# A change to a kernel

A Trainium2 kernel in raw Bass. Each change is traced through the code before it is run; then its result is given, and at the end why.

## The inputs

From the reference program:

~~~python
D_MODEL = 1024
BATCH = 1
SEQ = 256
DEPTH = 2
HEAD_DIM = 64
N_HEADS = D_MODEL // HEAD_DIM
SB_HEADS = N_HEADS // 4
DIL_HEADS = N_HEADS - SB_HEADS
DIL_PATTERNS = ((128, 1), (512, 4), (2048, 16))
DIL_GROUP_HEADS = DIL_HEADS // len(DIL_PATTERNS)
OUT_WIDTH = (SB_HEADS + DIL_GROUP_HEADS) * HEAD_DIM
BLOCK = 128
N_BUCKETS = 32
MAX_DISTANCE = 2048
D_FF = 2816
RWKV_HEAD = 64
RWKV_HEADS = D_MODEL // RWKV_HEAD
D_DECAY_LORA = 64
D_AAA_LORA = 64
D_GATE_LORA = 160
NORM_EPS = 1e-6
GN_EPS = 64e-5
NEG_INF = -1e30
N_EVEN = (DEPTH + 1) // 2
N_ODD = DEPTH // 2
GRID_W = 64
CTX_LEN = 256
Q_BLOCK = 128
ROPE_THETA = 10000.0
EPS = 1e-6
N_MOD = 6
N_BRANCH = 3
CONV_DIM = 512
CONV_WIDTH = 31
MLA_HEADS = 8
MLA_Q_RANK = 384
MLA_KV_RANK = 256
MLA_NOPE = 64
MLA_ROPE = 32
MLA_V = 64
MLA_QK = MLA_NOPE + MLA_ROPE
GQA_HEADS = 8
GQA_KV_HEADS = 2
GQA_HEAD_DIM = 64
GQA_GROUP = GQA_HEADS // GQA_KV_HEADS
FFN_CONV_WIDTH = 3
MLA_SCALE = MLA_QK ** -0.5
def setup_inputs(seed=0):
    out = dict(first_inputs(seed))
    for name, value in second_inputs(seed + 1).items():
        if name != "x":
            out[name + "_2"] = value
    return out
def setup_inputs(seed=0):
    import zlib
    import numpy as np
    out = dict(_drawn_inputs(seed))
    spreads = {}
    factors = {'attn_q_norm': 7.578,
     'attn_k_norm': 7.41,
     'rw_w1': 8.0,
     'rw_w2': 8.0,
     'rw_a1': 3.104,
     'rw_a2': 3.08,
     'rw_kk': 5.546,
     'rw_lnx_g': 2.925,
     'rw_lnx_b': 8.0,
     'ctx_2': 4.494,
     'b_mod_2': 5.698,
     'g_norm1_2': 8.0,
     'g_norm2_2': 3.517,
     'b_gate_2': 8.0,
     'conv_dw_b_2': 8.0,
     'conv_ln_g_2': 8.0,
     'conv_ln_b_2': 8.0,
     'g_q_a_2': 8.0,
     'w_q_b_2': 3.815,
     'g_kv_a_2': 8.0,
     'g_mla_q_2': 8.0,
     'g_mla_k_2': 8.0,
     'g_gqa_q_2': 8.0,
     'g_gqa_k_2': 8.0,
     'ffn_dw_b_2': 8.0}
    for name, (base, spread) in spreads.items():
        noise = np.random.default_rng([zlib.crc32(name.encode()), seed]).standard_normal(out[name].shape)
        drawn = base * np.exp(spread * noise) if base else spread * noise
        out[name] = __import__('jax').numpy.asarray(drawn.astype(out[name].dtype))
    for name, factor in factors.items():
        out[name] = (out[name] * factor).astype(out[name].dtype)
    return out
~~~

## The kernel

This version passes the check below. Parts that the changes do not touch are left out, as marked.

~~~python
from contextlib import ExitStack
import concourse.bass as bass
import concourse.mybir as mybir
import numpy as np
F32 = mybir.dt.float32
F32R = mybir.dt.float32r
BF16 = mybir.dt.bfloat16
ALU = mybir.AluOpType
ACT = mybir.ActivationFunctionType
AX_X = mybir.AxisListType.X
P = 128
D = 1024
KT = D // P
S = 256
NT = S // P
HD = 64
# ... lines 17 to 21 left out
SB_HEADS, DIL_HEADS, GROUP = 4, 12, 4
SCALE = HD ** -0.5
RW_HEADS = 16
DECAY = float(np.exp(-0.5))
CONV, TAPS = 512, 31
QR, KVR = 384, 256
# ... lines 28 to 34 stand in the diff
MOD_FFNS = 4
MOD_ROUNDS = MOD_GROUPS // MOD_FFNS
QUARTERS = 4
RING = 3
BLOCKS = 16
TILE = BLOCKS * P
# ... lines 41 to 65 left out
def t5_bucket(dist):
    if dist < 16:
        return dist
    large = 16 + int(np.float32(np.log(np.float32(dist) / np.float32(16))) / np.float32(np.log(2048 / 16)) * np.float32(16))
    return min(large, 31)
def constants():
    i = np.arange(P)
    c = np.zeros((P, NC), np.float32)
    put = lambda name, a: c.__setitem__((slice(None), slice(CCOL[name], CCOL[name] + a.shape[1])), a)
# ... lines 75 to 77 left out
    columns = np.zeros((P, 62))
    columns[np.arange(P), 14 + i // HD] = 1
    columns[np.arange(P), 46 + i // HD] = 1
    put("head_columns", columns)
    put("both_rows", ((i[:, None] % 32 == i[None, 0:16]) & (i[:, None] < ROOTS)).astype(np.float32))
    put("head_ones", (i[:, None] // HD == i[None] // HD).astype(np.float32))
    put("upto", (i[:, None] <= i[None]).astype(np.float32))
    put("above", (i[:, None] < i[None]).astype(np.float32))
    n = SMALL
    put("small_above", (i[:, None] % n < np.arange(n)[None]).astype(np.float32))
    above = (i[:, None] < i[None]).astype(np.float32)
    keep = np.concatenate([above, np.ones((P, P), np.float32), above], 1)
    sb = np.concatenate([keep, np.where(keep > 0, 0, NEG), (i[:, None] >= i[None])], 1).astype(np.float32)
    one_hot = np.zeros((32, TOEP), np.float32)
    mask = np.zeros((DIL_HEADS, TOEP), np.float32)
# ... lines 93 to 99 left out
    return c, sb, one_hot, mask
def rope_constants():
    def tables(dim):
        nf = dim // 4
        inv = (1.0 / (np.float32(10000.0) ** (np.arange(nf, dtype=np.float32) / np.float32(nf)))).astype(np.float32)
        t = np.arange(S)
# ... lines 106 to 126 stand in the diff
STREAM_H_AT = 29440
ARENA = STREAM_H_AT + KT * S
HALF = TILE // 2
MOVING, STATIONARY = 128, 352
ROOTS = 48
class Link:
    def __init__(self, eng, sem):
        self.eng, self.sem, self.n, self.loop = eng, sem, 0, 0
    def mark(self, ins):
        ins.then_inc(self.sem, 1)
        self.n += 1
    def wait(self):
        self.eng.wait_ge(self.sem, self.loop + self.n)
    def __call__(self, ins):
        self.mark(ins)
# ... lines 142 to 159 left out
def build(nc, d, out, ffn_tiles, stream_tiles):
    tiles = d["weights"].shape[0]
    ctx = ExitStack()
    with ctx:
        def sb(name, cols, dt=F32, parts=P):
            return ctx.enter_context(nc.sbuf_tensor(name, [parts, cols], dt))
# ... lines 166 to 186 left out
        arena = sb("arena", ARENA)
        def parts(name, at, *shape):
            return nc.alloc_sbuf_tensor_at(name, [P, *shape], F32R, offset=arena_at + 4 * at)
        act_parts = parts("act_parts", 0, 2, 2, 2 * S)
        stream_high = parts("stream_high", STREAM_H_AT, KT, S)
        stream_low = nc.alloc_sbuf_tensor_at("stream_low", [P, KT, S], F32R, offset=h_at)
        w_parts = parts("w_parts", SPLIT_AT, 2, 2, TILE)
        h_parts = parts("h_parts", H_PARTS_AT, 2, KT, S)
        normed_parts = nc.alloc_sbuf_tensor_at("normed_parts", [P, 2, KT, S], F32R, offset=half_at + (MOVING - STATIONARY) % 512)
        latent_parts = [parts("latent_high", 25088, 4, S), parts("latent_low", 26112, 4, S)]
        grouped_parts = [parts("grouped_high", 27264, 4, S), parts("grouped_low", 28288, 4, S)]
        conv_parts = [parts("conv_high", 20992, 4, S), parts("conv_low", 22016, 4, S)]
        branch_parts = [parts("branch_high", 27264, KT, S), parts("branch_low", STREAM_H_AT, KT, S)]
        ps = ctx.enter_context(nc.psum_tensor("ps", [P, 8, 512], F32))
# ... lines 201 to 205 left out
        def carve(at, *shape, parts=P):
            n = int(np.prod(shape))
            v = arena[0:parts, at:at + n]
            if len(shape) == 2:
                v = v.rearrange("p (a b) -> p a b", a=shape[0])
            if len(shape) == 3:
                v = v.rearrange("p (a b c) -> p a b c", a=shape[0], b=shape[1])
            return v
        sq = carve(0, KT, S)
# ... lines 215 to 228 left out
        merged_parts = [parts("merged_high", 14336, 4, S), parts("merged_low", 10240, 4, S)]
        flipped = carve(22912, DIL_HEADS, S)
        one_hot = carve(0, TOEP, parts=32)
        dmask = carve(384, TOEP, parts=DIL_HEADS)
        drow = carve(768, 384, parts=DIL_HEADS)
        rel = carve(1152, DIL_HEADS, parts=32)
# ... lines 235 to 267 left out
        T_first = [carve(16384 + 1024 * c, RW_HEADS, HD, parts=HD) for c in range(NT)]
# ... lines 269 to 287 left out
        spread = [parts("spread_table", 2048, D)[0:ROOTS, :], parts("spread_ones", 20480, D)[0:ROOTS, :]]
        y = h
        y_parts = [parts("y_high_home", 4096, KT, S), parts("y_low_home", 6144, KT, S)]
# ... lines 291 to 294 left out
        gp = [carve(4096 + 1032 * i, 4, S + 2) for i in range(2)]
        tc = [carve(6160 + 1024 * i, 4, S) for i in range(2)]
        cx = carve(8400, KT, S)
        mod = [vec[:, VCOL["mod"] + 96 * l:VCOL["mod"] + 96 * l + 96].rearrange("p (m c) -> p m c", c=2) for l in range(DEPTH)]
        gain_mod = carve(10448, KT)
# ... lines 300 to 307 stand in the diff
        v_g = carve(18408, 2 * NT, P)
        gates = carve(18944, 24, S)
        q_m = carve(25088, MH, S)
        q_g = carve(27136, 4, S)
        qa = carve(28160, 3, S)
        kva = carve(28928, 2, S)
        branches = carve(5240, KT, S)
        glu = carve(2048, 4, S + TAPS - 1)
# ... lines 316 to 321 stand in the diff
        std_m = carve(6264, MH, S)
        den_of = carve(8312, MH + GH, NT)
        prob = carve(5240, 2, 2, 512)
        pT = [carve(7288, 2 * NT, S), glu_gate, carve(0, 2 * NT, S), carve(1024, 2 * NT, S)]
        weighed = carve(STREAM_H_AT, 4, S)
# ... lines 327 to 329 left out
        STREAMS = [dict(i=0, x=cx, cond=1, layer=0, slot=0, rope=False, full=True, ready="c_ready", need=0),
                   dict(i=1, x=x[:], cond=0, layer=0, slot=S, rope=True, full=True, ready="x_ready", need=6),
                   dict(i=2, x=cx, cond=1, layer=1, slot=0, rope=False, full=False, ready="c_ready", need=2),
                   dict(i=3, x=x[:], cond=0, layer=1, slot=S, rope=True, full=True, ready="x_ready", need=8)]
        NORMS = {0: 6, 1: 8, 2: 10, 3: 11}
        FULL = {0: 0, 1: 1, 3: 2}
# ... lines 336 to 352 left out
        NAMES = """freed const_loaded x_loaded gate_scaled normed_high normed_low squares_added zero_set act_step dve_step pool_step
            sq_ready ss_ready std_ready h_ready x_ready gate_ready up_ready gate_used act_ready last_act down_done bank_done h_scaled
            mm_ready mm_evac proj_ready side_in bias_mm bias_row bias_out bias_ready flip_ready flip_used
            v_ready v_evac qk_sq qk_normed mixed_high mixed_low sb_z sb_abs sb_log sb_sp sb_neg sb_cum sb_arg sb_w sb_o merged_ready
            dl_s dl_max dl_e dl_p dl_t dl_pt dl_o out_done
            kept_h mix_ready rw_pow rw_decay rw_factor rw_factors rw_sq table_ss table_sqrt table_inverse table_spread rw_r_out rw_rk rw_side bonus_sum bonus_done
# ... lines 359 to 365 stand in the diff
        @block.sync
        def _(sp):
            sp.dma_start(x[:], d["x"].rearrange("p (k t) -> p k t", k=KT)).then_inc(s["x_loaded"], 16)
            sp.dma_start(vec[:], d["vec"]).then_inc(s["x_loaded"], 16)
            for t in range(2):
# ... lines 371 to 390 left out
            def behind_halves(t):
                split = t["halves"]
                both = lambda tile: 2 * tile in split and 2 * tile + 1 in split
# ... lines 394 to 406 left out
                refill(t["tile"] + again, upto - again, s["half_low"], t["half"] + split.index(2 * again) + 2, 2)
# ... lines 408 to 422 left out
        def _(pool):
            nc.gpsimd.memset(zero_row[:], 0.0).then_inc(s["zero_set"], 1)
            def ffn(n):
                if n == 0:
                    pool.wait_ge(s["const_loaded"], 16)
                if n == MOD_FFNS - 1:
                    pool.wait_ge(s["y_ready"], 1)
                    pool.dma_start(cx.rearrange("p k t -> p (k t)"), d["ctx"]).then_inc(s["side_in"], 16)
                    pool.dma_start(rope, d["rope"]).then_inc(s["side_in"], 16)
                if n:
                    pool.wait_ge(s["x_ready"], (0, 2, 3, 5)[n] * QUARTERS)
                for c in range(2):
                    pool.dma_start(cond_row[c], d["cond"][:, c * D:(c + 1) * D].broadcast_to((P, D))).then_inc(s["cond_in"], 16)
# ... lines 436 to 465 left out
            ffn(3)
            def gated_channels(t):
                edge = TAPS // 2
                pool.wait_ge(s["mm_evac"], t["mm"] + 11)
                link.mark(nc.gpsimd.memset(glu[:, :, 0:edge], 0.0))
# ... lines 471 to 479 stand in the diff
            mm_n = [0]
            def warm(bank, count, cols=S):
                for _ in range(count):
                    pe.matmul(ps[:, bank, 0:cols], C("ones"), const[:, 0:cols], start=True, stop=True)
            def norm(n, bank=4, squares=norm_sq):
# ... lines 485 to 514 left out
            def ffn(n, h_need, ahead=None):
# ... lines 516 to 595 left out
                def down(t, i, buf, j, last=False):
# ... lines 597 to 601 left out
                    for r, m in order:
# ... lines 603 to 607 left out
                        cols = slice(r * S, (r + 1) * S)
# ... lines 609 to 646 left out
                else:
                    if ahead is not None:
                        norm(ahead, 3, sq)
# ... lines 650 to 701 left out
            def split_pairs(count):
                for _ in range(count):
                    split_one((0, 1))
# ... lines 705 to 882 left out
            def rwkv():
                mm0 = mm_n[0]
                rows = [slice(0, HD), slice(HD, P)]
# ... lines 886 to 889 left out
                def done():
# ... lines 891 to 1190 left out
            def one(widths, kt, rhs):
                pe.wait_ge(s["mm_evac"], mm_n[0] - 3)
                for m, rows in widths:
                    for k in range(kt):
                        mm = pe.matmul(ps[rows, mm_n[0] % 4, m * S:(m + 1) * S], w.take()[:, 0:rows.stop - rows.start], rhs(k),
# ... lines 1196 to 1199 left out
            left = {0: (s["x_ready"], 6 * QUARTERS), 1: (s["c_ready"], 2 * QUARTERS), 2: (s["x_ready"], 8 * QUARTERS), 3: (s["mk_std"], 3)}
            def latent_key_sums(t):
                pe.wait_ge(s["mk_sq"], t["i"] + 1)
                for b in range(4):
                    mm = pe.matmul(ps[0:QK, 4 + b, :], C("ones")[0:QK, 0:QK], sq[0:QK, 2 * b:2 * b + 2, :].rearrange("p a b -> p (a b)"),
                                   start=True, stop=True)
                mm.then_inc(s["mk_ss"], 1)
            def stream(t):
                i, full, slot = t["i"], t["full"], t["slot"]
                flat = lambda v: v.rearrange("p a b -> p (a b)")
# ... lines 1210 to 1212 left out
                if full:
                    split_one((0, 1))
                    split_one((0, 1))
                    split_pairs(2)
# ... lines 1217 to 1220 left out
                if full:
                    split_pairs(2)
# ... lines 1223 to 1230 left out
                for k in range(2):
                    mm = pe.matmul(ps[:, 4, 0:S], C("ones"), sq[:, k, :], start=(k == 0), stop=(k == 1))
                key_ss = pe.matmul(ps[:, 7, 0:S], C("head_ones"), sq_g[:, 4, :], start=True, stop=True)
                if full:
                    def query_sums(at):
                        if at < 6:
                            tt, k = at // 3, at % 3
                            pe.matmul(ps[:, 5, tt:tt + 1], halves_of(sq[:, 2 + k, :], tt), C("ones", 1), start=(k == 0), stop=(k == 2))
                        elif at < 14:
                            b, tt = (at - 6) // 2, at % 2
                            to = 2 + 4 * b + tt
                            mm = pe.matmul(ps[:, 5, to:to + 3:2], halves_of(sq_g[:, b, :], tt), C("head_ones")[:, 0:P:HD], start=True, stop=True)
# ... lines 1243 to 1245 left out
                    split_pairs(1)
                    for p in range(MH // 2):
                        one([(0, slice(0, QK)), (1, slice(0, QK))], 3, lambda k: qa[:, k, :])
# ... lines 1249 to 1251 left out
                pe.wait_ge(s["in_normed"], 2 * i + 1)
# ... lines 1253 to 1272 left out
                gates_at = lambda: split_pairs(2)
                if full:
                    n = FULL[i]
                    pe.wait_ge(s["mq_sq"], n + 1)
                    def head_sums(at):
                        mm = pe.matmul(ps[:, 6, at:at + 1], halves_of(sq[0:QK, at // 2, :], at % 2), C("ones", 1)[0:QK], start=True, stop=True)
                        if at == 2 * MH - 1:
                            mm.then_inc(s["mq_ss"], 1)
                    split_one((0, 1), among=head_sums)
                    split_pairs(1)
# ... lines 1283 to 1309 stand in the diff
                    if j < MH:
                        return q_m[0:QK, j, :], k_m[0:QK, j, 0:keys], j // 2, j % 2
                    b, half = (j - MH) // 2, (j - MH) % 2
                    r = slice(half * HD, (half + 1) * HD)
                    return q_g[r, b, :], k_g[r, 0:keys], b, half
                two_banks = lambda j: 2 * ((j + 2) % 3)
                def scores(j):
                    q, k, _, _ = head(j)
                    if j >= 3:
                        pe.wait_ge(s["at_pt"], base + j - 2)
                    if j == MH + 2:
                        pe.wait_ge(s["at_norm"], 5 * n + 2)
                    for tt in range(NT):
                        mm = pe.matmul(ps[:, two_banks(j) + tt, 0:keys], q[:, tt * P:(tt + 1) * P], k, start=True, stop=True)
                    mm.then_inc(s["at_s"], 1)
                def shares(group, pair):
                    pe.wait_ge(s["at_norm"], 5 * n + 2 * group + 1)
                    pe.wait_ge(s["at_pt"], base + (MH, HEADS - 2)[group])
                    for tt in range(NT):
                        for b in range(4):
                            to = (b % 2) * S + tt * P
                            mm = pe.transpose(ps[:, pair + b // 2, to:to + P], flat(shared[:, tt, 2 * b:2 * b + 2, :]), C("ident"))
                    mm.then_inc(s["at_s"], 1)
                def turn(j):
                    pe.wait_ge(s["at_e"], base + j + 1)
# ... lines 1335 to 1338 left out
                    mm.then_inc(s["at_t"], 1)
                def weigh(j, part):
                    pe.wait_ge(s["at_pt"], base + j + 2)
# ... lines 1342 to 1345 left out
                    for c in part:
                        for i in (j, j + 1):
# ... lines 1348 to 1351 left out
                            if c == keys // P - 1:
                                mm.then_inc(s["at_o"], 1)
# ... lines 1354 to 1364 left out
                pe.wait_ge(s["roped"], n + 1)
# ... lines 1366 to 1386 left out
                pe.wait_ge(s["at_norm"], 5 * n + 4)
                def channel_sums(behind):
# ... lines 1389 to 1393 left out
                    if behind == 2:
                        pe.wait_ge(s["glu_sq"], n + 1)
                        for k in range(4):
                            mm = pe.matmul(ps[:, 5, 0:S], C("ones"), sq[:, k, :], start=(k == 0), stop=(k == 3))
# ... lines 1398 to 1458 left out
        def _(actv):
# ... lines 1460 to 1462 left out
            def squares(src, need, into):
                count = need[1]
                for p in range(QUARTERS):
# ... lines 1466 to 1469 left out
                    a(into[:, 2 * p:2 * p + 2, :], src[:, 2 * p:2 * p + 2, :], ACT.Square).then_inc(s["sq_ready"], 1)
# ... lines 1471 to 1473 left out
            def norm(n, src, need):
                squares(src, need, norm_sq)
# ... lines 1476 to 1552 left out
            def copy_pairs(dsts, func=ACT.Copy):
                for dst in dsts:
                    actv.wait_ge(s["mm_ready"], mm_n[0] + 1)
                    a(dst, ps[:, mm_n[0] % 4, :].rearrange("p (m t) -> p m t", m=2), func).then_inc(s["mm_evac"], 1)
# ... lines 1557 to 1568 left out
            def attention():
# ... lines 1570 to 1582 left out
                def take_bias(b):
                    actv.wait_ge(s["flip_ready"], b + 1)
                    rows = ps[:, 2 + b % 2, :].rearrange("p (n w) -> p n w", n=2)
                    a(bias[:, 2 * b:2 * b + 2, P:SBW], rows, ACT.Copy)
                    a(bias[:, 2 * b:2 * b + 2, 0:P], rows[:, :, P:S], ACT.Copy).then_inc(s["flip_used"], 1)
# ... lines 1588 to 1593 left out
                def turned(j):
# ... lines 1595 to 1646 left out
            def rwkv(h_need):
                mm0 = mm_n[0]
                def evac(dst, func, bias=0.0, last=True, rows=P, m=None, incs=1):
                    actv.wait_ge(s["mm_ready"], mm_n[0] + 1)
                    src = ps[0:rows, mm_n[0] % 4, :]
                    src = src.rearrange("p (m t) -> p m t", m=2) if m is None else src[:, m * S:(m + 1) * S]
# ... lines 1653 to 1663 left out
                def keys(p):
                    at = (2 if p == 0 else 10 + p) + mm0
                    actv.wait_ge(s["mm_ready"], at + 1)
                    for m in (2 * p, 2 * p + 1):
                        src = ps[:, at % 4, (m % 2) * S:(m % 2 + 1) * S]
# ... lines 1669 to 1729 left out
                for i, dst in enumerate((k_tok, b_tok)):
                    a(dst, ps[:, 4 + 2 * i:6 + 2 * i, :].rearrange("p b t -> p (b t)"), ACT.Copy).then_inc(s["rw_turned"], 1)
# ... lines 1732 to 1812 left out
            def conv_ffn(n, t):
                base, at = n * FPAIRS, (n - 4) * FPAIRS
                high, _ = splitter(n)
                def step(j, buf, i, t, first=False):
                    def side_out(side, need, done):
                        actv.wait_ge(s[need], base + j + 1)
                        a(gp[buf][:, 2 * side:2 * side + 2, 1:S + 1], ps[:, 2 * buf + side, :].rearrange("p (m t) -> p m t", m=2),
                          ACT.Copy).then_inc(s[done], 1)
# ... lines 1821 to 1855 left out
            def stream(t):
                i, full, slot, l = t["i"], t["full"], t["slot"], t["layer"]
                def evac(dst, func=ACT.Copy, bias=0.0, last=True, rows=slice(0, P), cols=slice(0, 512), fold=2, square=None, squared=None, gain=None):
                    ahead(t)
                    actv.wait_ge(s["mm_ready"], mm_n[0] + 1)
                    src = ps[rows, mm_n[0] % 4, cols]
                    if fold:
                        src = src.rearrange("p (m t) -> p m t", m=fold)
# ... lines 1864 to 1889 left out
                if i == 3:
                    actv.wait_ge(s["mk_normed"], 3)
# ... lines 1892 to 1934 left out
                if full:
                    n = FULL[i]
                    high_halves(t, 24)
                    actv.wait_ge(s["mq_ss"], n + 1)
                actv.wait_ge(s["mm_evac"], mm_n[0])
                a(sq[0:QK], k_m[0:QK, :, slot:slot + S], ACT.Square).then_inc(s["mk_sq"], 1)
                if not full:
                    high_halves(STREAMS[3], 4)
                if full:
                    merge_gates(0, 2)
                    actv.wait_ge(s["q_summed"], n + 1)
                    a(q_scale, q_sum[:, 0:2 * HEADS], ACT.Sqrt)
                actv.wait_ge(s["in_normed"], 2 * i + 2)
                actv.wait_ge(s["mk_ss"], i + 1)
                root(std_flat, sums, QK).then_inc(s["mk_std"], 1)
# ... lines 1950 to 1957 left out
                def spread_shares(group, pair):
                    actv.wait_ge(s["at_s"], 18 * n + (11, 18)[group])
                    a(weighed, ps[:, pair:pair + 2, :].rearrange("p b (m t) -> p (b m) t", m=2), ACT.Copy).then_inc(s["at_norm"], 1)
                def exponentials(j):
                    actv.wait_ge(s["at_max"], base + j + 1)
                    if j >= 2:
                        actv.wait_ge(s["at_t"], base + j - 1)
# ... lines 1965 to 1967 left out
                    ins.then_inc(s["at_e"], 1)
# ... lines 1969 to 1972 left out
                for j in range(HEADS):
                    actv.wait_ge(s["at_t"], base + j + 1)
                    if j >= 4:
                        actv.wait_ge(s["at_o"], base + j - 3)
                    a(pT[j % 4][:, 0:keys // P, :], ps[:, two_banks(j):two_banks(j) + keys // S, :].rearrange("p b (c t) -> p (b c) t", c=2), ACT.Copy)\
                        .then_inc(s["at_pt"], 1)
# ... lines 1979 to 1988 left out
                actv.wait_ge(s["at_norm"], 5 * n + 5)
# ... lines 1990 to 2030 left out
        def _(dve):
# ... lines 2032 to 2224 left out
            def spread_table(i):
                rows = C("both_rows", RW_HEADS)[0:ROOTS].unsqueeze(2).broadcast_to((ROOTS, RW_HEADS, HD))
                link.mark(nc.vector.tensor_copy(spread[i].rearrange("p (n c) -> p n c", n=RW_HEADS), rows))
            def attention():
# ... lines 2229 to 2231 left out
                flat = lambda v: v.rearrange("p a b -> p (a b)")
# ... lines 2233 to 2319 left out
            def rwkv(mm0):
                flat = lambda v: v.rearrange("p a b -> p (a b)")
                wide = lambda name: C(name).unsqueeze(1).broadcast_to((P, 4, P))
                rows = [slice(0, HD), slice(HD, P)]
                pair = lambda v, p: flat(v[:, 2 * p:2 * p + 2, :])
                parts = lambda v, n: v.rearrange("p (n t) -> p n t", n=n)
# ... lines 2326 to 2373 left out
                tt(cum, cum, mid.unsqueeze(2).broadcast_to((P, 2 * KT, P + 1)), ALU.subtract).then_inc(s["rw_pow"], 1)
# ... lines 2375 to 2452 left out
                def solution(c):
                    for g in range(2):
                        dve.wait_ge(s["top_C"], 4 * c + 2 + g + 1)
                        nc.vector.tensor_copy(Tt[c][0:HD, 8 * g:8 * g + 8, HD:P], parts(ps[0:HD, 6 + g, :], 8)).then_inc(s["top_T"], 1)
# ... lines 2457 to 2459 left out
                def outputs(c, g):
                    dve.wait_ge(s["rw_y"], 2 * c + g + 1)
                    nc.vector.tensor_copy(y[:, 4 * g:4 * g + 4, c * P:(c + 1) * P], parts(ps[:, g, :], 4)).then_inc(s["rw_ys"], 1)
# ... lines 2463 to 2540 left out
            def conv_ffn(n, t):
# ... lines 2542 to 2547 left out
                def step(j, buf, i, t, first=False):
                    def taps(side):
                        for tap, q in [(tap, 2 * side + m) for tap in range(3) for m in range(2)]:
                            f = (22 if q < 2 else 0) + 2 * j + q % 2
                            src = gp[buf][:, q, tap:tap + S]
                            if tap == 0:
                                link.mark(ts(tc[buf][:, q, :], src, col(f + w_at), col(f + b_at), ALU.mult, ALU.add))
                                continue
                            dve.wait_ge(link.sem, link.loop + link.n - 1 + (q % 2 if tap == 2 else 0))
                            ins = stt(out=tc[buf][:, q, :], in0=src, scalar=col(f + w_at + 44 * tap), in1=tc[buf][:, q, :],
                                      op0=ALU.mult, op1=ALU.add)
                            if tap == 1:
                                link.mark(ins)
# ... lines 2561 to 2591 left out
                def last_step():
                    j = FPAIRS - 1
                    def channel(q):
                        f, src = (22 if q < 2 else 0) + 2 * j + q % 2, lambda tap: gp[0][:, q, tap:tap + S]
                        link(ts(tc[0][:, q, :], src(0), col(f + w_at), col(f + b_at), ALU.mult, ALU.add))
                        link(stt(out=tc[0][:, q, :], in0=src(1), scalar=col(f + w_at + 44), in1=tc[0][:, q, :], op0=ALU.mult, op1=ALU.add))
                        stt(out=tc[0][:, q, :], in0=src(2), scalar=col(f + w_at + 88), in1=tc[0][:, q, :], op0=ALU.mult, op1=ALU.add)\
# ... lines 2599 to 2604 left out
                    for r in range(2):
                        channel(2 + r)
                        cols = slice(r * S, (r + 1) * S)
# ... lines 2608 to 2633 left out
            def gain_ahead(t):
                stream_gain(t)
                for k in range(KT):
                    link.mark(ts(scaled_x[:, k, :], t["x"][:, k, :], gain_mod[:, k:k + 1], None, ALU.mult))
            def open_ahead(t):
# ... lines 2639 to 2641 left out
                for q in range(QUARTERS):
                    ks = slice(2 * q, 2 * q + 2)
                    tt(h[:, ks, :], scaled_x[:, ks, :], rstd[:, 1:2, 0:S].broadcast_to((P, 2, S)), ALU.mult).then_inc(s["h_scaled"], 1)
                shifted_low(t["layer"], t["cond"], 0, stream_high, stream_low, "stream_h_high", t["i"] + 1, "stream_h_low")
                lows(t, 2)
            def stream(t, mm):
                i, full, slot, l = t["i"], t["full"], t["slot"], t["layer"]
                flat = lambda v: v.rearrange("p a b -> p (a b)")
                key = k_g[:, slot:slot + S]
# ... lines 2651 to 2653 left out
                if full:
                    dve.wait_ge(s["in_ss"], i + 1)
                    rank, grouped = q_sum[:, 2 * HEADS:2 * HEADS + 2], q_sum[:, 2 * MH:2 * HEADS]
                    link.mark(ts(rank, ps[:, 5, 0:2], QK * NORM_EPS / QR, QK * NORM_EPS * NORM_EPS, ALU.mult, ALU.add))
                    link.mark(ts(grouped, ps[:, 5, 2:2 + 2 * GH], HD * NORM_EPS, None, ALU.add))
# ... lines 2659 to 2663 left out
                ins.then_inc(s["in_normed"], 1)
# ... lines 2665 to 2667 left out
                scale(key, V("g_gqa_k", l), stds[:, 1, :]).then_inc(s["in_normed"], 1)
                qf, kf = flat(q_m[0:QK]), k_m[0:QK, :, slot:slot + S]
                def depthwise_conv(blocks, taps=range(TAPS)):
                    for tap in taps:
                        for b in blocks:
                            wt, src = V("conv_w", (TAPS * l + tap) * 4 + b), glu[:, b, tap:tap + S]
                            if tap == 0:
                                link.mark(ts(conv[:, b, :], src, wt, V("conv_b", 4 * l + b), ALU.mult, ALU.add))
                                continue
                            dve.wait_ge(link.sem, link.n - len(blocks) + 1 + (blocks.index(b) if tap == TAPS - 1 else 0))
                            ins = stt(out=conv[:, b, :], in0=src, scalar=wt, in1=conv[:, b, :], op0=ALU.mult, op1=ALU.add)
                            if tap == TAPS - 1:
                                ins.then_inc(s["glu_in"], 1)
                            else:
                                link.mark(ins)
                if full:
                    n = FULL[i]
# ... lines 2685 to 2692 left out
                    dve.wait_ge(s["mq_ss"], n + 1)
                    by_head = lambda v: v.rearrange("p (j t) -> p j t", t=NT)
                    tt(by_head(q_sum[:, 0:2 * MH]), by_head(ps[:, 6, 0:2 * MH]), rank.unsqueeze(1).broadcast_to((P, MH, NT)), ALU.add)\
                        .then_inc(s["q_summed"], 1)
# ... lines 2697 to 2701 left out
                dve.wait_ge(s["mk_std"], i + 1)
                def key_reciprocals(heads):
                    for j in heads:
                        link.mark(nc.vector.reciprocal(std_m[0:QK, j, :], std_m[0:QK, j, :]))
                        if full:
                            lows(t, 27 + j)
                        else:
                            lows(STREAMS[i + 1], 5 + j)
                def scale_keys():
                    link.wait()
                    scale(kf, V("g_mla_k", l)[0:QK], std_m[0:QK]).then_inc(s["mk_normed"], 1)
                if full:
                    link.mark(nc.vector.reciprocal(q_scale, q_scale))
                if not t["rope"]:
                    key_reciprocals(range(MH))
                    scale_keys()
                    if not full:
                        return
                    for tap in range(23, TAPS):
# ... lines 2721 to 2757 stand in the diff
                two_banks = lambda j: 2 * ((j + 2) % 3)
                def row_max(j):
                    dve.wait_ge(s["at_s"], 18 * n + j + (j >= MH + 2) + 1)
                    m = nmax[:, j % 4, :]
                    link(nc.vector.tensor_reduce(m, ps[:, two_banks(j):two_banks(j) + 2, 0:keys], AX_X, ALU.max))
                    stt(out=m, in0=m, scalar=-1.0, in1=q_scale[:, 2 * j:2 * j + 2], op0=ALU.mult, op1=ALU.mult).then_inc(s["at_max"], 1)
                def low_part(number, into, whole, ms=slice(0, 4)):
# ... lines 2765 to 2767 left out
                def inverse_sums(group):
                    dve.wait_ge(s["at_e"], base + MH * group + MH)
                    of = den_of[:, MH * group:MH * group + MH, :]
                    link(nc.vector.reciprocal(of, of))
                    nc.vector.tensor_copy(shared, of.rearrange("p i t -> p t i").unsqueeze(3).broadcast_to((P, NT, MH, HD))).then_inc(s["at_norm"], 1)
                def weighed_heads(group):
                    dve.wait_ge(s["at_o"], base + MH * group + MH)
                    dve.wait_ge(s["at_norm"], 5 * n + 2 * group + 2)
                    tt(weighed, attended, weighed, ALU.mult).then_inc(s[("part_high", "at_norm")[group]], 1)
# ... lines 2777 to 2780 left out
                for j in range(HEADS):
# ... lines 2782 to 2791 left out
                    if t["rope"] and j < MH:
# ... lines 2793 to 2795 left out
                    elif t["rope"] and j < HEADS - 3:
                        depthwise_conv((3,), range(11 + 4 * (j - MH), 15 + 4 * (j - MH)))
                    elif not t["rope"] and j != 3 and j < HEADS - 3:
# ... lines 2799 to 2803 left out
                for b in range(4):
                    link.mark(stt(out=conv[:, b, :], in0=ps[:, 4, 0:S], scalar=-1.0 / CONV, in1=conv[:, b, :], op0=ALU.mult, op1=ALU.add))
                link.wait()
                tt(flat(sq[:, 0:4, :]), flat(conv), flat(conv), ALU.mult).then_inc(s["glu_sq"], 1)
                lows(t, 48)
                low_part(2, grouped_parts, weighed)
                pair_of = lambda p: slice(2 * p, 2 * p + 2)
                for at_b, b in enumerate((1, 2, 0)):
                    for p in range(4):
                        at = mm + 31 + 4 * at_b + p
                        dve.wait_ge(s["mm_ready"], at + 1)
                        g, o = flat(gates[:, 8 * b + 2 * p:8 * b + 2 * p + 2, :]), flat(branches[:, 2 * p:2 * p + 2, :])
                        if at_b == 0:
                            tt(o, ps[:, at % 4, :], g, ALU.mult).then_inc(s["mm_evac"], 1)
                        else:
                            tt(g, ps[:, at % 4, :], g, ALU.mult).then_inc(s["mm_evac"], 1)
                            dve.wait_ge(s["mm_evac"], at + 1)
                            if at_b == 1:
                                link.mark(tt(o, o, g, ALU.add))
# ... lines 2823 to 2829 left out
                        if at_b == 0 and p == 3:
                            dve.wait_ge(s["glu_std"], n + 1)
                            link(nc.vector.reciprocal(rstd[:, 0, 0:S], std[:, 0, 0:S]))
                            tt(conv, conv, rstd[:, 0, 0:S].unsqueeze(1).broadcast_to((P, 4, S)), ALU.mult).then_inc(s["glu_norm"], 1)
# ... lines 2834 to 2859 left out
def blocks_of(m, by="m"):
    k, n = m.shape
# ... lines 2862 to 2874 left out
def stream_blocks(a, l, full):
    cuts, at = {}, 0
    for name, width in (("value", CONV), ("gate", CONV), ("qa", QR), ("kva", KVR), ("kr", ROPE), ("gq", GH * HD), ("gk", GKV * HD),
# ... lines 2878 to 2882 left out
    cuts["kr"] = np.pad(cuts["kr"], ((0, 0), (NOPE, P - QK)))
    q_b = a["w_q_b_2"][l].reshape(QR, MH, QK)
    kv_b = a["w_kv_b_2"][l].reshape(KVR, MH, NOPE + HD)
    keys = [blocks_of(kv_b[:, :, :NOPE].reshape(KVR, -1)), blocks_of(kv_b[:, :, NOPE:].reshape(KVR, -1), "k")]
# ... lines 2887 to 2894 left out
def padding(blocks):
    return np.zeros((-sum(len(b) for b in blocks) % BLOCKS, P, P), np.float32)
# ... lines 2897 to 2934 left out
def pack_vectors(a):
    rows = {n: a[m] for n, m in (("ffn_norm", "ffn_norm"), ("mix_norm", "mix_norm"), ("rw_mix", "rw_mix"), ("w0", "rw_w0"),
# ... lines 2937 to 2943 left out
        rows[n] = np.concatenate([a[m], a[m]], 1)
    for n, m in (("g_mla_q", "g_mla_q_2"), ("g_mla_k", "g_mla_k_2")):
        rows[n] = np.pad(a[m], ((0, 0), (0, P - QK)))
# ... lines 2947 to 2968 left out
~~~

## The check

Each version is built for the chip and then run in the instruction-level simulator with its race detector on. The run must end, and the outputs must be finite and agree with the reference within bounds. A version can fail by a data race, a semaphore race, a deadlock, NaN or inf, wrong values, a read of memory that it has not written, or a refusal by the build. The simulator fills memory that was never written with NaN and refuses most reads of bytes that still belong to an earlier tile.

## Change 1, to the kernel above

~~~diff
--- before.py
+++ after.py
@@ -28,7 +28,7 @@
 MH, NOPE, ROPE, QK = 8, 64, 32, 96
 GH, GKV = 8, 2
 DEPTH = 2
-ROPE_COLS = 2 * P + 4 * S
+ROPE_COLS = 4 * S
 FTILES = 3 * FPAIRS
 MOD_GROUP = 3
 MOD_GROUPS = DEPTH * 48 // MOD_GROUP
@@ -106,21 +106,14 @@
         ang_r = (t // 64).astype(np.float32)[:, None] * inv
         ang_c = (t % 64).astype(np.float32)[:, None] * inv
         ang = np.concatenate([ang_r, ang_r, ang_c, ang_c], -1).T
-        rot = np.zeros((dim, dim), np.float32)
-        for i in range(nf):
-            rot[nf + i, i], rot[i, nf + i] = -1, 1
-            rot[3 * nf + i, 2 * nf + i], rot[2 * nf + i, 3 * nf + i] = -1, 1
-        return rot, np.cos(ang).astype(np.float32), np.sin(ang).astype(np.float32)
+        sign = np.where(np.arange(dim) // nf % 2, 1, -1)[:, None]
+        return np.cos(ang).astype(np.float32), (sign * np.sin(ang)).astype(np.float32)
     c = np.zeros((P, ROPE_COLS), np.float32)
-    rot, cos, sin = tables(ROPE)
-    c[NOPE:QK, NOPE:QK] = rot
-    c[:NOPE, 2 * P:2 * P + S] = 1
-    c[NOPE:QK, 2 * P:2 * P + S], c[NOPE:QK, 2 * P + S:2 * P + 2 * S] = cos, sin
-    rot, cos, sin = tables(HD)
+    c[NOPE:QK, 0:S], c[NOPE:QK, S:2 * S] = tables(ROPE)
+    cos, sin = tables(HD)
     for i in range(2):
         r = slice(i * HD, (i + 1) * HD)
-        c[r, P + i * HD:P + (i + 1) * HD] = rot
-        c[r, 2 * P + 2 * S:2 * P + 3 * S], c[r, 2 * P + 3 * S:] = cos, sin
+        c[r, 2 * S:3 * S], c[r, 3 * S:] = cos, sin
     return c
 SPLIT_AT = 19000
 H_PARTS_AT = 27264
@@ -300,8 +293,7 @@
         nmax = carve(8378, 4, 2)
         rden = carve(10468, 2, 2)
         rope = carve(10472, ROPE_COLS)
-        rot_m, rot_g = rope[0:QK, 0:QK], rope[:, P:2 * P]
-        cos_m, sin_m, cos_g, sin_g = [rope[:, 2 * P + S * i:2 * P + S * (i + 1)] for i in range(4)]
+        cos_m, sin_m, cos_g, sin_g = [rope[:, S * i:S * (i + 1)] for i in range(4)]
         k_m = carve(11752, MH, 2 * S)
         k_g = carve(15848, 2 * S)
         v_m = carve(16360, 2 * NT, MH * HD)
@@ -316,6 +308,8 @@
         glu_gate = carve(3192, 4, S)
         conv = carve(4216, 4, S)
         sq_g = carve(5240, 5, S)
+        key_turned = carve(28160, S)
+        keys_turned = carve(6264, MH, S)
         stds = carve(6520, 2, S)
         q_sum = carve(8312, 2 * (MH + GH) + 2)
         q_scale = carve(8312 + 2 * (MH + GH) + 2, 2 * (MH + GH))
@@ -359,7 +353,7 @@
             bonus_biased rw_turned rw_v_turned rwA rwA_copied rwA_masked rw_ab diag_kept small_done small_zero small_spread top_B top_Bs top_C top_T rw_x rw_xs rw_u rw_us rw_y rw_s rw_ys rw_ys2 rw_s0
             gn_sum gn_mean gn_sq y_ready
             c_ready cond_in cond_ready mod_used mod_done w_high w_low h_high h_low half_high half_low half_used stream_h_high stream_h_low up_used conv_done silu_ready in_sq in_ss in_std in_normed glu_gated glu_in glu_sum glu_sq glu_ss glu_std glu_norm part_high part_low branch_sum
-            mq_sq mq_ss q_summed mk_sq mk_ss mk_std mk_normed rot_m_done rot_used roped at_s at_max at_e at_norm at_t at_pt at_o""".split()
+            mq_sq mq_ss q_summed mk_sq mk_ss mk_std mk_normed rope_moved grouped_moved roped at_s at_max at_e at_norm at_t at_pt at_o""".split()
         sems = {n: sem(n) for n in NAMES}
         s = sems
         block = ctx.enter_context(nc.Block())
@@ -471,9 +465,24 @@
                 link.mark(nc.gpsimd.memset(glu[:, :, edge + S:S + 2 * edge], 0.0))
                 link.wait()
                 nc.gpsimd.tensor_tensor(glu[:, :, edge:edge + S], glu[:, :, edge:edge + S], glu_gate, ALU.mult).then_inc(s["glu_gated"], 1)
+            def swapped(dst, src, rows, n, done):
+                for at in range(rows.start, rows.stop, n):
+                    other = at + n if (at - rows.start) // n % 2 == 0 else at - n
+                    pool.dma_start(dst[at:at + n], src[other:other + n]).then_inc(s[done], 16)
+            def rope_rows(t):
+                i, slot = t["i"], t["slot"]
+                pool.wait_ge(s["in_normed"], 2 * i + 2)
+                swapped(sq_g[:, 0:4, :], q_g, slice(0, P), HD // 4, "grouped_moved")
+                swapped(key_turned, k_g[:, slot:slot + S], slice(0, P), HD // 4, "grouped_moved")
+                pool.wait_ge(s["mk_ss"], i + 1)
+                swapped(sq, q_m, slice(NOPE, QK), ROPE // 4, "rope_moved")
+                pool.wait_ge(s["mk_normed"], i + 1)
+                swapped(keys_turned, k_m[:, :, slot:slot + S], slice(NOPE, QK), ROPE // 4, "rope_moved")
             for t in STREAMS:
                 if t["full"]:
                     gated_channels(t)
+                if t["rope"]:
+                    rope_rows(t)
         @block.tensor
         def _(pe):
             w = Weights(pe, ring, loaded, s["freed"])
@@ -1283,27 +1292,7 @@
                     pe.wait_ge(s["q_summed"], n + 1)
                 latent_key_sums(t)
                 gates_at()
-                if t["rope"]:
-                    r = 2 * t["layer"]
-                    pe.wait_ge(s["mk_std"], i + 1)
-                    for b in range(4):
-                        mm = pe.matmul(ps[0:QK, 4 + b, :], rot_m, flat(q_m[0:QK, 2 * b:2 * b + 2, :]), start=True, stop=True)
-                    mm.then_inc(s["rot_m_done"], 1)
-                    gates_at()
-                    pe.wait_ge(s["in_normed"], 2 * i + 2)
-                    pe.wait_ge(s["rot_used"], r + 1)
-                    for b in range(2):
-                        pe.matmul(ps[:, 4 + b, :], rot_g, flat(q_g[:, 2 * b:2 * b + 2, :]), start=True, stop=True)
-                    pe.matmul(ps[:, 6, 0:S], rot_g, k_g[:, slot:slot + S], start=True, stop=True).then_inc(s["rot_m_done"], 1)
-                    gates_at()
-                    pe.wait_ge(s["mk_normed"], i + 1)
-                    pe.wait_ge(s["rot_used"], r + 2)
-                    for b in range(4):
-                        mm = pe.matmul(ps[0:QK, 4 + b, :], rot_m, k_m[0:QK, 2 * b:2 * b + 2, slot:slot + S], start=True, stop=True)
-                    mm.then_inc(s["rot_m_done"], 1)
-                    split_pairs(3)
-                else:
-                    split_pairs(7)
+                split_pairs(7)
                 keys = slot + S
                 base = HEADS * n
                 def head(j):
@@ -2721,37 +2710,34 @@
                         depthwise_conv((0, 1, 2), range(tap, tap + 1))
                         lows(t, tap + 12)
                 else:
-                    over = lambda v, parts, n: v[0:parts].unsqueeze(1).broadcast_to((parts, n, S))
-                    fold = lambda v: v.rearrange("p b (m t) -> p (b m) t", m=2)
-                    key_reciprocals(range(4))
-                    dve.wait_ge(s["rot_m_done"], 3 * l + 1)
-                    tt(sq[0:QK], fold(ps[0:QK, 4:8, :]), over(sin_m, QK, MH), ALU.mult).then_inc(s["rot_used"], 1)
-                    key_reciprocals(range(4, MH))
+                    over = lambda v, n: v.unsqueeze(1).broadcast_to((v.shape[0], n, S))
+                    turned = slice(NOPE, QK)
+                    q_t, k_t, sq_t, keys_t = q_m[turned], kf[turned], sq[turned], keys_turned[turned]
+                    key_reciprocals(range(MH))
                     scale_keys()
+                    dve.wait_ge(s["rope_moved"], 128 * l + 64)
+                    link.mark(tt(sq_t, sq_t, over(sin_m[turned], MH), ALU.mult))
                     lows(t, 35)
-                    link(tt(q_m[0:QK], q_m[0:QK], over(cos_m, QK, MH), ALU.mult))
+                    link(tt(q_t, q_t, over(cos_m[turned], MH), ALU.mult))
                     lows(t, 36)
-                    dve.wait_ge(s["rot_m_done"], 3 * l + 2)
-                    link.mark(tt(sq_g[:, 0:4, :], fold(ps[:, 4:6, :]), over(sin_g, P, 4), ALU.mult))
-                    tt(sq_g[:, 4, :], ps[:, 6, 0:S], sin_g, ALU.mult).then_inc(s["rot_used"], 1)
+                    tt(q_t, q_t, sq_t, ALU.add)
                     lows(t, 37)
-                    dve.wait_ge(s["rot_used"], 2 * l + 1)
-                    link(tt(qf, qf, flat(sq[0:QK]), ALU.add))
+                    dve.wait_ge(s["grouped_moved"], 256 * (l + 1))
+                    link.mark(tt(sq_g[:, 0:4, :], sq_g[:, 0:4, :], over(sin_g, 4), ALU.mult))
+                    link.mark(tt(key_turned, key_turned, sin_g, ALU.mult))
                     lows(t, 38)
-                    link.mark(tt(q_g, q_g, over(cos_g, P, 4), ALU.mult))
+                    link.mark(tt(q_g, q_g, over(cos_g, 4), ALU.mult))
                     link(tt(key, key, cos_g, ALU.mult))
                     lows(t, 39)
-                    dve.wait_ge(s["rot_m_done"], 3 * l + 3)
-                    link.mark(tt(sq[0:QK], fold(ps[0:QK, 4:8, :]), over(sin_m, QK, MH), ALU.mult))
+                    dve.wait_ge(s["rope_moved"], 128 * (l + 1))
+                    link.mark(tt(keys_t, keys_t, over(sin_m[turned], MH), ALU.mult))
                     lows(t, 40)
-                    dve.wait_ge(s["mk_normed"], i + 1)
-                    link(tt(kf, kf, over(cos_m, QK, MH), ALU.mult))
+                    link(tt(k_t, k_t, over(cos_m[turned], MH), ALU.mult))
                     lows(t, 41)
-                    dve.wait_ge(s["rot_used"], 2 * l + 2)
                     tt(flat(q_g), flat(q_g), flat(sq_g[:, 0:4, :]), ALU.add)
-                    tt(key, key, sq_g[:, 4, :], ALU.add)
+                    tt(key, key, key_turned, ALU.add)
                     lows(t, 42)
-                    tt(kf, kf, sq[0:QK], ALU.add)
+                    tt(k_t, k_t, keys_t, ALU.add)
                 nc.vector.memset(rden, 0.0).then_inc(s["roped"], 1)
                 lows(t, 44)
                 keys, base = slot + S, HEADS * n
~~~

### Trace

1. The hunks, in order.
   - `ROPE_COLS` drops from 1280 to 1024.
   - `tables` returns cos and a signed sin. The `rot` matrices and the ones in rows 0 to 63 go.
   - `cos_m, sin_m, cos_g, sin_g` move to `rope` columns 0, 256, 512 and 768.
   - New views: `key_turned` (28160, 256 columns) and `keys_turned` (6264, 2048 columns).
   - `rot_m_done` and `rot_used` leave; `rope_moved` and `grouped_moved` enter.
   - Pool gains `swapped` and `rope_rows`: DMAs into `sq_g`, `key_turned`, `sq` and `keys_turned`.
   - PE loses its rotation matmuls in banks 4 to 7 and the waits `mk_std`, `in_normed`, `rot_used` and `mk_normed`.
   - DVE reads the moved rows instead of PSUM.

2. Table. Does the sign match the old matrix? The old `rot[nf + i, i] = -1`, used as a transposed stationary operand, gives output i = -input[nf+i], and output nf+i = +input[i]. The new `sign` is -1 where `arange(dim) // nf` is even and 1 where it is odd. `swapped` takes `other = at + n` for even groups and `at - n` for odd ones. For `ROPE = 32`, nf is 8 and `n = ROPE // 4` is 8: rows 64, 72, 80, 88 take from 72, 64, 88, 80. For `HD = 64`, n is 16 and there are eight groups over 128 rows, with period 2, so both heads are right. Rows 0 to 63 had cos 1 and sin 0 before; now they are not touched. The values agree.

3. Table size. 4 × 256 = 1024 columns, filled by `0:S`, `S:2 * S`, `2 * S:3 * S` and `3 * S:`. `rope` ends at 11496, before `k_m` at 11752. The DMA `pool.dma_start(rope, d["rope"])` follows the same constant, as far as the printed lines show.

4. PE block. Does the weight stream keep its count? Before, after the first `gates_at()`: 2 + 2 + 3 = 7 pairs; now `split_pairs(7)`. Equal. The removed waits guarded only the rotations and their banks; the scores still wait on `roped`.

5. DVE operands. `q_t`, `sq_t`, `keys_t`, `k_t`, `cos_m[turned]` and `sin_m[turned]` all start at partition 64 with 32 partitions. The Trainium skill warns of two SBUF inputs starting in different quadrants; here each pair starts in quadrant 2, and the grouped ones at partition 0. Nothing is left there.

6. `keys_turned` covers 6264 to 8312, exactly `std_m`, plus `stds` (6520 to 7032) and `sq_g[:, 4, :]` (6264 to 6520). Does the DMA land while `std_m` is read? Pool does `pool.wait_ge(s["mk_normed"], i + 1)`, and `scale_keys` increments `mk_normed` on the instruction that reads `std_m`. `key_ss` read `sq_g[:, 4, :]` much earlier, before `in_normed`. `prob` and `pT[0]` over this range are written after `roped`. Closed by the `mk_normed` wait.

7. `sq` rows 64 to 95: squares of the query, then of the latent keys, live there. `pool.wait_ge(s["mk_ss"], i + 1)` comes after `latent_key_sums` has read them, and ACT waited `mm_evac` at `mm_n[0]` before that square, so `q_m` is evacuated. Closed.

8. `key_turned` shares 28160 to 28416 with `qa[:, 0, :]`. Can PE still be reading `qa` in `one(..., 3, lambda k: qa[:, k, :])`? Pool waits only `in_normed` 2i+2 here. On PE the query projections stand before `pe.wait_ge(s["in_normed"], 2 * i + 1)`, while `in_ss` apparently belongs to the sums printed above them. Whether ACT's order forces the projections to finish before `in_std` lies in left-out lines. This stays open as a possible data race.

9. `sq_g[:, 0:4, :]` and `q_g`: DVE's `in_normed` follows `dve.wait_ge(s["in_ss"], i + 1)`, which follows the squares' sums. The grouped count is 8 + 8 DMAs × 16 = 256 per rope stream; the wait `256 * (l + 1)` is 256 for stream 1 and 512 for stream 3, the full total each time. A full total cannot be met by a part. Closed.

10. `rope_moved`. Each `swapped` over `slice(NOPE, QK)` issues 32 / 8 = 4 DMAs, 64 in count; two sets give 128 per layer. DVE's first wait is `128 * l + 64`: 64 for stream 1, 192 for stream 3. The second is 128, then 256. Can increments of the second set meet the first wait? Pool issues set A into `sq`, waits `mk_normed` i+1, then issues set B into `keys_turned`. No line makes pool wait for set A to complete.

11. What holds set B back? Only `mk_normed`, which DVE increments in `scale_keys()`. In DVE's order, `key_reciprocals(range(MH))` and `scale_keys()` come before `dve.wait_ge(s["rope_moved"], 128 * l + 64)`. So set B can be issued while DVE is waiting, or before it starts to wait. If three and a half DMAs of A have landed (56) and half of one of B (8), the semaphore reads 64 and the wait passes with part of A missing.

12. Does queue order close that? Both sets are issued from pool. The Trainium skill's DMA page says two DMAs through the same engine are not ordered, nothing orders DMAs across the 16 engines, and two in flight sharing one semaphore let a later DMA's early completions fill the count. That is this case. DVE then reads `sq_t` and rewrites `q_t`, still a source for A. For stream 3 the 192 wait has the same shape; layer 0's 128 were all awaited before.

13. Remaining DVE order. `link(tt(q_t, ...))` waits for every marked instruction, so the add sees both products; the adds into `q_g`, `key` and `k_t` follow later `link` waits. Deadlock: `mk_normed` depends on `mk_std`, not on the moves, and pool's earlier waits come from PE, ACT and DVE lines ahead of the rotation. No cycle appears.

14. Weighing. The values, shapes and spaces hold. The `rope_moved` fault is structural: an intermediate threshold on a semaphore that a second set of unordered DMAs also raises, with its issue released before the wait. It does not depend on an unseen line. The `qa` overlap is only possible. The data hazard on `sq_t` is a consequence of the ambiguous wait. The forecast is a report of a semaphore race on `rope_moved` at the first rope stream.

Verdict before the run: it fails with a semaphore race (chance of passing: 17 in 100).

### Result

The version failed with a data race.

~~~text
RaceCondition: Single-core race (core 0)
WRITE(arena) without proper synchronization with prior op READ(arena) which is PE instruction #12004, but this WRITE is only synchronized with PE instructions through #11985. The current op is SDMA packets on SWDGE queue 0 (qPoolDynamic) engines 0,1,2,3,4,5,6,7,8,9,10,11,12,13,14,15 (#56 on engine 0).
Prior Instruction I-9242 :  PE Matmult wait:S[mm_evac]>=89 out=[dt.float32@ps_set:[[4096, 96], [1, 256]]] in=[dt.float32@arena_set+28160:[[31488, 128], [1, 256]], dt.float32@ring_set+2304:[[6144, 128], [1, 96]]] start_tensor_calc=True stop_tensor_calc=False tile_size=(128, 128) tile_position=(0, 0) 
Current Instruction I-865 :  PL DMACopy out=[dt.float32@arena_set+28160:[[31488, 16], [1, 256]]] in=[dt.float32@arena_set+519912:[[31488, 16], [1, 256]]] queue=qPoolDynamic mode=Copy oob_is_err=True cce_op=AluOpType.bypass single_packet=False ant_dge_precooked=False  update:S[grouped_moved]+=16
~~~

## Trying a fix

Step 8: the `key_turned` DMA (I-865) overwrites `qa` at 28160 while PE #12004 (I-9242) still reads it; pool is synchronized only through #11985. The `mk_ss` wait follows every `qa` read, so the DMA moves behind it. Steps 10 to 12 found the separate `rope_moved` fault, mended too.

~~~diff
--- before.py
+++ after.py
@@ -474,8 +474,9 @@
                 pool.wait_ge(s["in_normed"], 2 * i + 2)
                 swapped(sq_g[:, 0:4, :], q_g, slice(0, P), HD // 4, "grouped_moved")
+                pool.wait_ge(s["mk_ss"], i + 1)
                 swapped(key_turned, k_g[:, slot:slot + S], slice(0, P), HD // 4, "grouped_moved")
-                pool.wait_ge(s["mk_ss"], i + 1)
                 swapped(sq, q_m, slice(NOPE, QK), ROPE // 4, "rope_moved")
                 pool.wait_ge(s["mk_normed"], i + 1)
+                pool.wait_ge(s["rope_moved"], 128 * t["layer"] + 64)
                 swapped(keys_turned, k_m[:, :, slot:slot + S], slice(NOPE, QK), ROPE // 4, "rope_moved")
             for t in STREAMS:
~~~

PE raises `mk_ss` after the query projections in its own order, so no `qa` read is left when `key_turned` is written. The added wait orders the second set's increments after the 64 that DVE counts, and 128 and 256 stay full totals. Neither wait depends on later DVE work, so no cycle appears. The remaining risk is an overlap of `sq` or `keys_turned` with a use in left-out lines, which the first message may have hidden. Chance of passing: 81 in 100.

The patched version passed the check.

The run confirms that the two edits together pass; the patched version was not run on a chip. The patch cures the overlap on `qa` by a real order, and the `rope_moved` wait is not proven, since no run tested it alone. Given up: the `key_turned` copies can no longer run beside the latent key sums, nor the second `rope_moved` set beside the first. A semaphore of its own for the second set would also mend the count.

## Why change 1 failed

A buffer that another engine reads may be overwritten only after its last readers, by a wait that reaches them. The message reports that pool's waits reach PE only through #11985, while the read of `qa` is #12004. Before the change there was no `key_turned`: the rotated key went through PSUM into `sq_g[:, 4, :]`.

A chip would be exposed too: the Trainium skill's overview says that engines synchronise only through semaphores. An early copy could put key rows into the query projection. Not run.

The trace in hindsight. Step 8 reached the place and quoted both sides, then left it open as "a possible data race" because the projections might be forced to finish before `in_std`. It named `in_ss` but drew no conclusion from it: `in_normed` answers sums (`in_ss`), and DVE reads the results of `query_sums` in bank 5 after that wait, while PE's code sets the query projections after the definition of `query_sums`. Nothing printed makes `in_normed` wait for them.

Steps 10 to 12 describe a real defect: the second set's increments are ordered neither after DVE's wait for 64 nor after the increments that it counts. The patched version makes pool wait for the first set before it issues the second. The failing run stopped earlier, so what the checker would say of the shared count was not seen. Step 14 gave its weight to the later of two faults, so the forecast named the wrong kind of failure: the `key_turned` copies precede both `rope_moved` sets on pool.

Step 7's argument holds, but in the failing version it served only the copies after the `mk_ss` wait, and the `key_turned` copies were issued before it. The patched version puts them behind that same wait.

To carry over. When a change carves a new buffer over an old one and fills it by DMA, list the old buffer's last readers and require that the writer's own waits reach each of them; a wait on a later-named stage that forked off earlier does not. Among several open hazards on one queue, expect the first report from the one whose instruction comes first, and still mend the others.
